# A change to a kernel

A Trainium2 kernel in raw Bass. Each change is traced through the code before it is run; then its result is given, and at the end why.

## The inputs

From the reference program:

~~~python
D_MODEL = 1024
BATCH = 1
SEQ = 512
DEPTH = 2
CHUNK = 64
MEM_LEN = 256
SGU_BLOCK = 128
A_GROUPS = 4
A_WIDTH = D_MODEL // 2
A_GROUP_DIM = A_WIDTH // A_GROUPS
POOL_WINDOWS = (2, 4, 8, 16)
B_WIDTH = D_MODEL // 2
B_GROUP_DIM = B_WIDTH // len(POOL_WINDOWS)
C_WIDTH = D_MODEL
CONV_K = 3
XATTN_HEADS = 4
XATTN_HEAD_DIM = D_MODEL // XATTN_HEADS
D_FF = ((8 * D_MODEL // 3 + 127) // 128) * 128
FFN_CONV_K = 3
LN_EPS = 1e-5
DEEPNORM_ALPHA = (2 * DEPTH) ** 0.25
DEEPNORM_BETA = (8 * DEPTH) ** -0.25
N_EVEN = (DEPTH + 1) // 2
N_ODD = DEPTH // 2
DEPTH_2 = 1
HEAD_DIM = 64
D_RWKV = 512
D_ATT = 512
D_MIX = D_RWKV + D_ATT
N_RWKV_HEADS = D_RWKV // HEAD_DIM
N_ATT_HEADS = D_ATT // HEAD_DIM
LORA_W = 64
LORA_A = 64
N_LEFT_CHUNKS = 8
BAND = (N_LEFT_CHUNKS + 1) * CHUNK
REL_CLIP = 128
N_REL = CHUNK + REL_CLIP
RMS_EPS = 1e-6
GN_EPS = 64e-5
D_SHIFT = 4 * D_RWKV + LORA_W + LORA_A
D_IN = D_SHIFT + 4 * D_ATT
_drawn_inputs = setup_inputs
def setup_inputs(seed=0):
    out = dict(first_inputs(seed))
    for name, value in second_inputs(seed + 1).items():
        if name != "x":
            out[name + "_2"] = value
    return out
def setup_inputs(seed=0):
    import zlib
    import numpy as np
    out = dict(_drawn_inputs(seed))
    spreads = {}
    factors = {'sgu_ln_g': 7.416,
     'sgu_ln_b': 8.0,
     'sgu_b': 2.964,
     'ffn_conv_b': 8.0,
     'b_ada_2': 4.616,
     'w2_2': 5.457,
     'k_k_2': 39.01,
     'k_a_2': 6.187,
     'lnx_g_2': 4.535,
     'lnx_b_2': 26.996,
     'q_norm_g_2': 8.0,
     'k_norm_g_2': 8.0,
     'rel_bias_2': 6.832}
    for name, (base, spread) in spreads.items():
        noise = np.random.default_rng([zlib.crc32(name.encode()), seed]).standard_normal(out[name].shape)
        drawn = base * np.exp(spread * noise) if base else spread * noise
        out[name] = jnp.asarray(drawn.astype(out[name].dtype))
    for name, factor in factors.items():
        out[name] = (out[name] * factor).astype(out[name].dtype)
    return out
~~~

## The kernel

This version passes the check below. Parts that the changes do not touch are left out, as marked.

~~~python
from contextlib import ExitStack
import concourse.bass as bass
from concourse import mybir
F = mybir.dt.float32
FR = mybir.dt.float32r
ALU = mybir.AluOpType
ACT = mybir.ActivationFunctionType
AX = mybir.AxisListType
P = 128
D = 1024
T = 512
DFF = 2816
ALPHA = 4.0 ** 0.25
NR = 4
NH = 5
# ... lines 16 to 27 left out
class Sig:
    def __init__(self, sem, step, engine, latest, counted):
        self.sem, self.step, self.engine, self.latest = sem, step, engine, latest
        self.counted, self.values, self.n = counted, {}, 0
    def up(self, *names):
        self.n += self.step
        for name in names:
            self.values[name] = self.n
        self.latest[self.engine] = (self.sem, self.n)
        return self.sem, self.step
    def at(self, name):
        return self.sem, 1 if self.counted is None else self.counted[name]
class Banks:
# ... lines 41 to 43 left out
    def take(self, name):
        i = self.idle.pop(0)
        self.former[name], self.holder[i], self.place[name] = self.holder.get(i), name, i
        return self.tiles[i]
    def back(self, *names):
        self.idle += [self.place[name] for name in names]
    def tile(self, name):
        return self.tiles[self.place[name]]
    def vacant(self, name):
        old = self.former[name]
        if old is None or self.counted is None:
            return []
        return [self.counted[old]]
    def empties(self, name, sig, *events):
        got = sig.up(*events)
        self.values[name] = (sig.sem, sig.n)
        return got
def build(nc, I, out):
    with ExitStack() as ctx:
# ... lines 63 to 72 left out
        SCR = sb("SCR", [P, 3136])
        CST = sb("CST", [P, 144])
        VEC = sb("VEC", [P, 384])
        SM = sb("SM", [P, 256])
# ... lines 77 to 82 left out
        VH, VL = [[sb(f"{name}{i}", [P, 2, 512]) for i in range(NH)] for name in ("VH", "VL")]
        LAST = sb("LAST", [P, 4096])
        PS = [ctx.enter_context(nc.psum_tensor(f"ps{i}", [P, 512], F)) for i in range(8)]
# ... lines 86 to 92 stand in the diff
        def semaphore(name):
            if name not in sems:
                sems[name] = ctx.enter_context(nc.semaphore(name))
            return sems[name]
        blank, counted = Blank(), None
        for engines in (None, nc):
            latest, sigs = {}, {}
            def sig(name, engine, step=1):
                if name not in sigs:
                    sigs[name] = Sig(semaphore(name), step, engine, latest, counted and counted[0][name])
# ... lines 103 to 109 stand in the diff
                counted = ({k: s.values for k, s in sigs.items()}, ps.values)
            else:
                block = ctx.enter_context(nc.Block())
                block.tensor(runs[0])
                block.vector(runs[1])
                block.scalar(runs[2])
# ... lines 116 to 122 stand in the diff
    stats = SM[:, 64:112].rearrange("p (t j s) -> p t j s", t=4, j=2)
    mv = SM[:, 112:120].rearrange("p (t s) -> p t s", s=2)
    vr, rs = SM[:, 120:124], SM[:, 124:128]
    def big(off, n, a=None):
        v = BIG[:, off:off + n]
        return v if a is None else v.rearrange("p (a b) -> p a b", a=a)
    def late(off, n, a=None):
        v = LATE[:, off:off + n] if off < 4096 else LAST[:, off - 4096:off - 4096 + n]
        return v if a is None else v.rearrange("p (a b) -> p a b", a=a)
    def k4(x):
        return x.rearrange("p (k n) -> p k n", k=4)
    vcol = {}
    for name, n in VEC_COLS:
        vcol[name] = sum(k for _, k in VEC_COLS[:len(vcol)])
# ... lines 137 to 211 left out
    n_in2, n_out2 = first["in2", "k"], first["out2", 0]
    raw_of = [i % NR for i in range(n_in2)] + [i % 3 for i in range(n_chunks - n_in2)]
    half_of = [(i + 1) % NH for i in range(n_in2)] + [i % 3 for i in range(n_out2 - n_in2)] + [0, 1, 2, 0, 1, 3, 4, 2]
    def before(places, i):
        return max((j for j in range(i) if places[j] == places[i]), default=None)
# ... lines 217 to 222 left out
    w_in = [sig(f"w_in{i}", "dma", 16) for i in range(NR)]
    w_hi, w_lo = sig("w_hi", "A"), sig("w_lo", "V")
    gemm, turn = sig("gemm", "PE"), sig("turn", "PE")
    x_hi, x_lo = sig("x_hi", "A"), sig("x_lo", "V")
    cst_in, vec_in = sig("cst_in", "dma", 16), sig("vec_in", "dma", 16)
    mem_in = [sig(f"mem_in{q}", "dma", 16) for q in range(2)]
    x_in = [sig(f"x_in{i}", "dma", 16) for i in range(5)]
# ... lines 230 to 237 stand in the diff
    mix_pe, mix_a, mix_v, mix_g = sig("mix_pe", "PE"), sig("mix_a", "A"), sig("mix_v", "V"), sig("mix_g", "G")
    xa_pe, xa_a, xa_v = sig("xa_pe", "PE"), sig("xa_a", "A"), sig("xa_v", "V")
    ffn_a, ffn_v = sig("ffn_a", "A"), sig("ffn_v", "V")
    ada_pe, ada_v, ada_g = sig("ada_pe", "PE"), sig("ada_v", "V"), sig("ada_g", "G")
    c_a = sig("c_act", "A")
    sum_in = {name: [sig(f"sum_{name}{g}", "dma", 16) for g in range(2)] for name in ("t1", "t2", "t3", "t4")}
    tok_out, tok_in = sig("tok_out", "dma", 16), [sig(f"tok_in{i}", "dma", 16) for i in range(3)]
    dn_a = sig("dn_a", "A")
    made = {"hi": 0, "lo": 0, "w": 0}
    def hi_to(e, n):
        while made["hi"] < min(n, n_chunks):
# ... lines 249 to 251 left out
            if before(half_of, i) is not None:
                e.wait_ge(*gemm.at(("used", before(half_of, i))))
            if half_of[i] > 2 and i >= n_out2:
                e.wait_ge(*x_lo.at(("y2", 7)))
            e.activation(halves_of(i)[0][:, :, 0:w], raw(i)[:, :, 0:w], ACT.Copy).then_inc(*w_hi.up(i))
# ... lines 257 to 266 left out
    def load_to(e, n):
        while made["w"] < min(n, n_chunks):
            i = made["w"]
            if before(raw_of, i) is not None:
                e.wait_ge(*w_lo.at(before(raw_of, i)))
# ... lines 272 to 288 left out
    def gemm_t(e, stage, nm, ntok=T, side=None, ready=None, order=(0, 1, 2, 3)):
        i0 = first[stage]
        bs = [ps.take((stage, m)) for m in range(nm)]
        for c in range(4):
            i = i0 + c
            wh, wl = halves_of(i)
            e.wait_ge(*w_lo.at(i))
            if ready and c == 0:
                for kt in range(2):
                    e.wait_ge(*ready(x_hi, kt))
                    for m in range(nm):
                        ms = slice(128 * m, 128 * m + 128)
                        if kt == 0:
                            for w in ps.vacant((stage, m)):
                                e.wait_ge(*w)
                        e.matmul(bs[m][:, 0:ntok], wh[:, kt, ms], XH[:, kt, 0:ntok], start=kt == 0, stop=False)
                        e.matmul(bs[m][:, 0:ntok], wl[:, kt, ms], XH[:, kt, 0:ntok], start=False, stop=False)
                    e.wait_ge(*ready(x_lo, kt))
                    for m in range(nm):
                        r = e.matmul(bs[m][:, 0:ntok], wh[:, kt, 128 * m:128 * m + 128], XL[:, kt, 0:ntok], start=False,
                                     stop=False)
                r.then_inc(*gemm.up(("used", i)))
                continue
            for m in range(nm):
                if c == 0:
                    for w in ps.vacant((stage, m)):
                        e.wait_ge(*w)
                for k in range(2):
                    kt = 2 * c + k
                    if ready and m == 0:
                        e.wait_ge(*ready(x_lo, kt))
                    ms = slice(128 * m, 128 * m + 128)
                    r = mm3(e, bs[m][:, 0:ntok], wh[:, k, ms], wl[:, k, ms], XH[:, kt, 0:ntok], XL[:, kt, 0:ntok],
                            kt == 0, kt == 7)
                    if kt == 7:
                        r.then_inc(*gemm.up((stage, m), *[("used", i)] * (m == nm - 1)))
                    elif m == nm - 1 and k == 1:
                        r.then_inc(*gemm.up(("used", i)))
                if side and m == 1:
                    side()
            if side:
                side()
        ps.back(*[(stage, m) for m in order[:nm]])
    def gemm_c(e, stage, nm, side=None, per=2, each=iter(())):
# ... lines 333 to 390 left out
            e.activation(VT[:, t, 256 * n:256 * n + 256], ps.tile(("kvv", l, n, t))[:, 0:256], ACT.Copy).then_inc(
                *ps.empties(("kvv", l, n, t), kv_out, ("v", l, n, t)))
    def gemm_late(e, stage, nm, turned, order=(0, 1, 2, 3), fill=None):
# ... lines 394 to 423 left out
    def gemm_n(e, stage, xs, nc4, nt=4, final=None, ready=None, side=None):
# ... lines 425 to 427 left out
        def part(c, t):
# ... lines 429 to 441 left out
            if c == nc4 - 1:
                r.then_inc(*gemm.up((stage, t), *[("used", i)] * (t == nt - 1)))
            elif t == nt - 1:
                r.then_inc(*gemm.up(("used", i)))
# ... lines 446 to 469 left out
    def turn_act(e, n, t, hi=XH, halves=(0, 1)):
        for q in halves:
            e.wait_ge(*turn.at((n, t, q)))
            e.activation(hi[:, 4 * q:4 * q + 4, 128 * t:128 * t + 128], k4(ps.tile((n, t, q))[:, :]),
                         ACT.Copy).then_inc(*x_hi.up((n, t, q)))
    def turn_dve(e, n, t, hi=XH, lo=XL, halves=(0, 1)):
        for q in halves:
            e.wait_ge(*x_hi.at((n, t, q)))
            e.tensor_tensor(lo[:, 4 * q:4 * q + 4, 128 * t:128 * t + 128], k4(ps.tile((n, t, q))[:, :]),
                            hi[:, 4 * q:4 * q + 4, 128 * t:128 * t + 128].bitcast(F),
# ... lines 480 to 486 stand in the diff
    vt = big(2048, 2048, 4)
    ca = SM[:, 188:196]
    cc = VEC[:, vcol["c"]:vcol["c"] + 8]
# ... lines 490 to 493 left out
    def x_hi_act(e, i):
        e.wait_ge(*x_in[i].at("x"))
        e.activation(XH[:, x_part(i), :], xt[:, x_part(i), :], ACT.Copy).then_inc(*x_hi.up(("x", i)))
# ... lines 497 to 500 left out
    def v0_hi_act(e, k):
        e.wait_ge(*v0_in[k].at("w"))
        e.activation(WH[half_of[0]][:, k, :], RAW[0][:, k, :], ACT.Copy).then_inc(*w_hi.up(("v0", k), *[0] * k))
# ... lines 504 to 509 left out
    def v_pe(e):
# ... lines 511 to 528 left out
        r.then_inc(*gemm.up(("used", i0)))
        for c in range(1, 4):
# ... lines 531 to 533 left out
            for t in range(4):
# ... lines 535 to 537 left out
                if c == 3:
                    r.then_inc(*gemm.up((n, t), *[("used", i0 + c)] * (t == 3)))
                elif t == 3:
                    r.then_inc(*gemm.up(("used", i0 + c)))
# ... lines 542 to 549 left out
    def start_act(e):
# ... lines 551 to 558 left out
        for q in range(2):
            e.wait_ge(*mem_in[q].at("mem"))
            e.activation(MH[:, mem_part(q), :], memt[:, mem_part(q), :], ACT.Copy).then_inc(*x_hi.up(("mem", q)))
# ... lines 562 to 566 left out
        for n in range(7):
            hi_to(e, first["kvk", 0, n] + NH)
# ... lines 569 to 577 stand in the diff
        for k in range(2):
            x_lo_dve(e, k)
# ... lines 580 to 585 left out
        for q in range(2):
            e.wait_ge(*x_hi.at(("mem", q)))
            e.tensor_tensor(ML[:, mem_part(q), :], memt[:, mem_part(q), :], MH[:, mem_part(q), :].bitcast(F),
# ... lines 589 to 598 left out
        e.wait_ge(*vec_in.at("vec"))
        e.wait_ge(*c_a.at("tanh"))
# ... lines 601 to 609 stand in the diff
    def start_pool(e):
        e.wait_ge(*mem_in[1].at("mem"))
        e.dma_start(lg, I["sgu_ln_g"][0].partition_broadcast(P)).then_inc(*mixw_in.up())
        e.dma_start(lb, I["sgu_ln_b"][0].partition_broadcast(P)).then_inc(*mixw_in.up())
        e.dma_start(wmT, I["sgu_w_t"]).then_inc(*mixw_in.up())
        e.dma_start(sgb, I["sgu_b"][0].partition_broadcast(P)).then_inc(*mixw_in.up())
        e.dma_start(pw, I["pool_w"][0].rearrange("g c d -> c g d")).then_inc(*mixw_in.up("mixw"))
        e.dma_start(VEC[:, :], I["vec"]).then_inc(*vec_in.up("vec"))
    def start_sync(e):
        xs_in, w = I["x_t"].rearrange("p (k n) -> p k n", n=T), I["ab_w_in"][4]
# ... lines 620 to 626 left out
        for q in range(2):
            load_to(e, NR + q)
            e.dma_start(memt[:, mem_part(q), :], I["mem_t"].rearrange("p (k n) -> p k n", n=256)[:, mem_part(q), :]).then_inc(
                *mem_in[q].up("mem"))
        load_to(e, NR + 4)
        e.dma_start(CST[:, :], I["cst"]).then_inc(*cst_in.up("cst"))
        load_to(e, first["ab", "u"] + 4)
        for t in range(4):
            e.dma_start(XR[:, t, :], I["x"][0][128 * t:128 * t + 128, :]).then_inc(*xr_in.up("x"))
# ... lines 636 to 662 left out
    def out_ln_pe(e, n, ready):
        def behind(t):
            e.wait_ge(*cst_in.at("cst"))
# ... lines 666 to 928 left out
    def cross_act(e, l, turned):
# ... lines 930 to 940 left out
        def keys(h):
# ... lines 942 to 946 left out
            e.activation(Kh[h], KT[:, 2 * h:2 * h + 2, :], ACT.Copy).then_inc(*xa_a.up(("kh", l, h)))
        def memory(h):
            c = slice(256 * h, 256 * h + 256)
            e.wait_ge(*kv_out.at(("v", l, h, 1)))
            e.activation(Vh[:, :, c], VT[:, :, c], ACT.Copy).then_inc(*xa_a.up(("vh", l, h, 0), ("vh", l, h, 1)))
        def memory_new(n):
            hi_to(e, first["kvv", l, n] + 2)
            for t in range(2):
                e.wait_ge(*gemm.at(("kvv", l, n, t)))
                e.activation(Vh[:, t, 256 * n:256 * n + 256], ps.tile(("kvv", l, n, t))[:, 0:256], ACT.Copy).then_inc(
# ... lines 957 to 960 left out
        for b in range(2):
            hi_to(e, first["q", l, b] + 4 + NH)
            for m in range(4):
                e.wait_ge(*gemm.at((("q", l, b), m)))
                e.activation(Qh[4 * b + m], ps.tile((("q", l, b), m))[:, :], ACT.Copy).then_inc(*xa_a.up(("qh", l, 4 * b + m)))
# ... lines 966 to 983 left out
        def turns(h):
            for mt in range(2):
# ... lines 986 to 988 left out
                e.activation(PTh[h % 2][:, mt, :], ps.tile(("pt", l, h, mt))[:, :], ACT.Copy).then_inc(
                    *xa_a.up(("pt", l, h, mt)))
        def values(h):
            for d in range(2):
                e.wait_ge(*xa_pe.at(("pv", l, h, d)))
                e.activation(XH[:, 2 * h + d, :], ps.tile(("pv", l, h, d))[:, :], ACT.Copy).then_inc(
# ... lines 995 to 1003 left out
        for h in range(1, 4):
            if h < 3:
# ... lines 1006 to 1013 stand in the diff
        def keys(h):
            e.wait_ge(*xa_a.at(("kh", l, h)))
            e.tensor_tensor(Kl[h], KT[:, 2 * h:2 * h + 2, :], Kh[h].bitcast(F), ALU.subtract).then_inc(*xa_v.up(("kl", l, h)))
        def memory(h):
            c = slice(256 * h, 256 * h + 256)
            e.wait_ge(*xa_a.at(("vh", l, h, 1)))
            e.tensor_tensor(Vl[:, :, c], VT[:, :, c], Vh[:, :, c].bitcast(F), ALU.subtract).then_inc(
                *xa_v.up(("vl", l, h, 0), ("vl", l, h, 1)))
        def memory_new(n):
            c = slice(256 * n, 256 * n + 256)
            for t in range(2):
                e.wait_ge(*xa_a.at(("vh", l, n, t)))
                e.tensor_tensor(Vl[:, t, c], ps.tile(("kvv", l, n, t))[:, 0:256], Vh[:, t, c].bitcast(F),
                                ALU.subtract).then_inc(*ps.empties(("kvv", l, n, t), xa_v, ("vl", l, n, t)))
# ... lines 1028 to 1074 left out
        scores(3)
        for h in range(1, 4):
            if h < 3:
# ... lines 1078 to 1085 stand in the diff
        return n * len(ADA) // 80
    def side_slots(engine):
        count = [0]
        def side():
            for step in range(ada_due(count[0]), ada_due(count[0] + 1)):
# ... lines 1091 to 1163 stand in the diff
            hi_to(e, first["kvk", 1, 1] + 1)
        turn_act(e, turned, 2)
        turn_act(e, turned, 3)
        if l == 0:
            keys_act(e, 1, 1)
        for nb in range(10):
# ... lines 1170 to 1183 left out
    def gate_act(e, l, nb, i):
# ... lines 1185 to 1189 left out
        e.activation(gp[i][:, 2:514], ps.tile(key)[:, :], ACT.Copy).then_inc(*ps.empties(key, ffn_a, ("g", l, j)))
    def gelu_act(e, l, nb, i):
        j = 2 * nb + i
        e.wait_ge(*ffn_v.at(("c", l, j)))
        e.activation(gc[i], gc[i], ACT.Gelu_apprx_tanh, bias=vec(f"fcb{l}", j)).then_inc(*ffn_a.up(("gelu", l, j)))
    def up_dve(e, l, turned):
        side = side_slots(ada_step_dve(e))
# ... lines 1197 to 1203 left out
        for nb in range(11):
# ... lines 1205 to 1242 left out
        e.tensor_tensor(hT[:, j, :], gc[i], ps.tile((("up", l, nb), i))[:, :], ALU.mult).then_inc(
            *ps.empties((("up", l, nb), i), ffn_v, ("h", l, j)))
# ... lines 1245 to 1252 left out
    def token_sums(e, l, k):
# ... lines 1254 to 1260 left out
        else:
            e.wait_ge(*gemm.at(("kvv", 1, 3, 1)))
# ... lines 1263 to 1265 left out
        e.tensor_tensor(a21, a21, a22, ALU.subtract).then_inc(*ffn_v.up(("s1", l, k)))
# ... lines 1267 to 1270 left out
    def token_out(e, l, k):
        pair_of, last = token_place(l)
        e.wait_ge(*ffn_v.at(("s", l, k)))
        e.dma_start(d_tok[l][k][:, 0:512], pair_of).then_inc(*tok_out.up())
        e.dma_start(d_tok[l][k][:, 512:768], last).then_inc(*tok_out.up((l, k)))
    def token_in(e, l, i):
        name, k = LOADED[i]
# ... lines 1278 to 1284 stand in the diff
        if name == "B":
            e.wait_ge(*tok_out.at((l, k)))
            e.dma_start(ring[i % 3], d_tok[l][k][:, 0:512]).then_inc(*tok_in[i % 3].up((l, i)))
        else:
            e.wait_ge(*tok_out.at((l, 10)))
            e.dma_start(ring[i % 3][:, 0:256 * pair(k)].rearrange("p (k n) -> p k n", n=256),
                        d_tok[l][2 * k:2 * k + pair(k), :, 512:768].rearrange("k p n -> p k n")).then_inc(
# ... lines 1292 to 1294 left out
    RINGED = [n for kind in ("AB", "D", "E") for n in range(2, 40) if ITEMS[n][0] in kind]
# ... lines 1296 to 1324 left out
    def item_hi(e, l, n):
        name, k = ITEMS[n]
        if n < 2:
            e.wait_ge(*(gemm.at(("kvv", 1, 3, 1)) if l else xa_pe.at(("pv", 0, 3, 1))))
# ... lines 1329 to 1333 left out
        else:
            e.wait_ge(*gemm.at(("used", first["ffn", l] + item_last(RINGED[RINGED.index(n) - 8]))))
        if name == "A":
            e.wait_ge(*ffn_v.at(("s1", l, k)))
        elif name in "BD":
# ... lines 1339 to 1342 left out
        e.activation(item_view(n, item_home(l, n)[0]), item_from(n), ACT.Copy).then_inc(*x_hi.up(("item", l, n)))
# ... lines 1344 to 1458 left out
    def down_act(e, l):
# ... lines 1460 to 1466 left out
        for s in range(34):
            if s == 20:
                for u in range(2):
                    e.wait_ge(*gemm.at(("down", l, 1, u)))
                    e.activation(U[u], ps.tile(("down", l, 1, u))[:, :], ACT.Copy).then_inc(
# ... lines 1472 to 1479 left out
        hi_to(e, n_in2)
        square_act(e, 0)
        xn_act(e, 0)
# ... lines 1483 to 1490 stand in the diff
        n, i0 = ("ffn", l), first["ffn", l]
        limit = n_in2 if l else n_chunks
        def x(t, j):
# ... lines 1494 to 1564 left out
                item_lo(e, l, m)
        row_end(0)
# ... lines 1567 to 1582 stand in the diff
            xn_dve(e, 3)
            return
# ... lines 1585 to 1595 left out
    s1, ss, rq = SM[:, 172:180], SM[:, 180:184], SM[:, 184:188]
    xn = big(0, 4096, 4)
    rms_a, rms_v, rms_g = sig("rms_a", "A"), sig("rms_v", "V"), sig("rms_g", "G")
    def square_act(e, t):
# ... lines 1600 to 1602 left out
        e.activation(SCR[:, 0:1024], XR[:, t, :], ACT.Square, accum_out=ss[:, t:t + 1]).then_inc(*rms_a.up(("sq", t)))
    def xn_act(e, t):
        e.wait_ge(*rms_g.at(t))
        e.activation(xn[:, t, :], XR[:, t, :], ACT.Copy, scale=rq[:, t:t + 1]).then_inc(*rms_a.up(("xn", t)))
    def xn_dve(e, t):
        e.wait_ge(*rms_g.at(t))
        e.tensor_scalar(xn[:, t, :], XR[:, t, :], rq[:, t:t + 1], None, ALU.mult).then_inc(*rms_v.up(("xn", t)))
# ... lines 1610 to 1613 left out
        e.tensor_tensor(rq[:, t:t + 1], ss[:, t:t + 1], nhalf[:, 0:1], ALU.pow).then_inc(*rms_g.up(t))
    def early_pool(e):
# ... lines 1616 to 1626 stand in the diff
        return x.rearrange("p (a b) -> p a b", a=4)
    def flat(x):
        return x[:, :, :].rearrange("p a b -> p (a b)")
    h_pe, h_a, h_v = sig("h_pe", "PE"), sig("h_a", "A"), sig("h_v", "V")
    p2_pe, p2_a, p2_v, p2_g = sig("p2_pe", "PE"), sig("p2_a", "A"), sig("p2_v", "V"), sig("p2_g", "G")
    at_pe, at_a, at_v, at_g = sig("at_pe", "PE"), sig("at_a", "A"), sig("at_v", "V"), sig("at_g", "G")
    spx, spg, spb = sig("spill_x", "dma", 16), sig("spill_g", "dma", 16), sig("spill_b", "dma", 16)
    back_x, back_y = sig("back_x", "dma", 16), sig("back_y", "dma", 16)
    cb_in, sm_in = sig("cb_in", "dma", 16), sig("sm_in", "dma", 16)
    hs = [SCR[:, 512 * i:512 * i + 512] for i in range(4)]
    R, K, Vt = v4(B[4]), v4(B[5]), v4(L[0])
    GS = [SCR[:, 1536 + 512 * i:2048 + 512 * i] for i in range(3)]
# ... lines 1639 to 1656 stand in the diff
        for t in range(4):
            e.wait_ge(*(rms_a if t < 2 else rms_v).at(("xn", t)))
            for k in range(8):
                if t == 0:
                    for w in ps.vacant(("h", k)):
                        e.wait_ge(*w)
                for _ in range(1 + again.get((t, k), 0)):
                    r = e.transpose(ps.tile(("h", k))[:, 128 * t:128 * t + 128], xn[:, t, 128 * k:128 * k + 128], ident)
# ... lines 1665 to 1678 stand in the diff
        def affine(k):
            e.wait_ge(*h_pe.at(k))
            if k >= 4:
                e.wait_ge(*x_lo.at(("h2", k - 4)))
            e.activation(hs[k % 4], ps.tile(("h", k))[:, :], ACT.Identity, scale=s1[:, k:k + 1],
                         bias=mod[:, k:k + 1]).then_inc(*ps.empties(("h", k), h_a, k))
        for k in range(8):
# ... lines 1686 to 1688 left out
            e.activation(XH[:, k, :], hs[k % 4], ACT.Copy).then_inc(*x_hi.up(("h2", k)))
            if k == 1:
                hi_to(e, n_in2 + 3)
    def h_rows_dve(e):
# ... lines 1693 to 1699 stand in the diff
            e.wait_ge(*h_pe.at(k))
            if k >= 4:
                e.wait_ge(*x_lo.at(("h2", k - 4)))
            e.tensor_scalar(hs[k % 4], ps.tile(("h", k))[:, :], s1[:, k:k + 1], mod[:, k:k + 1], ALU.mult,
# ... lines 1704 to 1736 left out
    def norm_qk_act(e, i):
        for n in range(12):
            if n < 4:
# ... lines 1740 to 1745 left out
                e.wait_ge(*p2_a.at(("qkv", i, n)))
# ... lines 1747 to 1841 left out
    def att_act_run(e):
# ... lines 1843 to 1849 left out
        def turned(k):
# ... lines 1851 to 1854 left out
            e.activation(PTa[h % 2][:, 0:q + 1, 128 * q:128 * q + 128],
                         ps.tile(("ap", k))[:, 0:128 * (q + 1)].rearrange("p (m n) -> p m n", n=128),
                         ACT.Copy).then_inc(*ps.empties(("ap", k), at_a, ("ap", k)))
        yield from att_turns(scores, nothing, turned, nothing)
    def att_dve_run(e):
        def scores(n):
            i = n % 8
            for k in (n, n + 1):
# ... lines 1863 to 1866 left out
                if k < 4:
                    e.wait_ge(*p2_g.at("bias"))
# ... lines 1869 to 1873 left out
                if lo:
                    e.tensor_scalar(s[:, 0:lo], b[:, 0:lo], 0.125, bias(h, 0, 1), ALU.mult, ALU.add).then_inc(*at_v.up())
# ... lines 1876 to 1888 left out
        def values(j):
# ... lines 1890 to 1894 left out
            e.wait_ge(*p2_v.at(("ag", j)))
            e.scalar_tensor_tensor(out=sga[j], in0=sga[j], scalar=0.5, in1=ps.tile(("av", j))[:, :], op0=ALU.mult,
# ... lines 1897 to 1905 stand in the diff
    omu = SM[:, 64:81]
    HOME = {name: [x[:, m, :] for m in range(4)] for name, x in (("r", R), ("k", K), ("v", Vt))}
# ... lines 1908 to 1910 left out
    PER = {"r": 2, "v": 2}
    QKV = {"aq": (0, qtok), "ak": (1, ktok), "av": (2, va)}
    def shift_act(e, name, m):
        j, key = MU[name] + m, (("in2", name), m)
        e.wait_ge(*p2_v.at("omu"))
# ... lines 1916 to 1918 left out
        e.activation(HOME[name][m], ps.tile(key)[:, :], ACT.Copy, scale=omu[:, j:j + 1]).then_inc(
            *p2_a.up(("shift", name, m)))
    def shift_dve(e, name, m):
        o, key = HOME[name][m][:, 1:512], (("in2", name), m)
        e.wait_ge(*p2_a.at(("shift", name, m)))
        e.scalar_tensor_tensor(out=o, in0=ps.tile(key)[:, 0:511], scalar=vec("mu", MU[name] + m), in1=o, op0=ALU.mult,
                               op1=ALU.add).then_inc(*ps.empties(key, p2_v, (name, m)))
    def side_of(name, run, norm, late, closing):
# ... lines 1927 to 1933 left out
        def side():
# ... lines 1935 to 1944 left out
    def dense_pe(e, run, norm, late, closing):
# ... lines 1946 to 1950 left out
        for name in BESIDE:
            side = side_of(name, run, norm, late, closing)
# ... lines 1953 to 1956 left out
    def silu_act(e, m):
        if m:
            e.wait_ge(*p2_v.at(("gated", m - 1)))
        e.wait_ge(*p2_v.at(("g", m)))
        e.activation(GS[2], GS[m % 2], ACT.Tanh, scale=0.5).then_inc(*p2_a.up(("g", m)))
    def silu_dve(e, m):
        e.wait_ge(*p2_a.at(("g", m)))
# ... lines 1964 to 1999 left out
    def dense_act(e, run, norm, late, closing):
# ... lines 2001 to 2009 left out
        for name in BESIDE:
            side, per = side_of(name, run, norm, late, closing), PER.get(name, 4)
# ... lines 2012 to 2026 left out
    def dense_dve(e, run, norm, late, closing):
# ... lines 2028 to 2038 left out
        for name in BESIDE:
            side, per = side_of(name, run, norm, late, closing), PER.get(name, 4)
# ... lines 2041 to 2055 left out
    def dense_pool(e, run, norm, late, closing):
        next(run)
        for name in BESIDE:
            side = side_of(name, run, norm, late, closing)
# ... lines 2060 to 2135 left out
    def prep_act(e):
# ... lines 2137 to 2142 left out
        for mp in range(2):
# ... lines 2144 to 2146 left out
            for m in (2 * mp, 2 * mp + 1):
                for half, dst in ((0, LW), (1, TA)):
                    e.wait_ge(*pr_pe.at(("lora", m, half)))
                    e.activation(dst[:, m, :], ps.tile(("lora", m, half))[:, :], ACT.Tanh, scale=0.5,
                                 bias=hv[:, 4 * half + m:4 * half + m + 1]).then_inc(
# ... lines 2152 to 2155 left out
        for m in range(4):
            e.wait_ge(*pr_a.at(("lora", m, 1)))
            e.activation(X0[:, m, :], TA[:, m, :], ACT.Identity, scale=hka[:, m:m + 1],
                         bias=oka[:, m:m + 1]).then_inc(*pr_a.up(("x0", m)))
# ... lines 2160 to 2285 left out
    def b3(key, at=0, n=4):
# ... lines 2287 to 2293 left out
    def places(lv):
# ... lines 2295 to 2537 left out
            e.tensor_tensor(Y0[t][pp, 0:256], Y0[t][pp, 0:256], ps.tile(("by", c))[pp, 0:256], ALU.add).then_inc(*st_v.up())
            e.tensor_tensor(Y0[t][pp, 256:512], Y0[t][pp, 256:512], ps.tile(("by", c))[other, 256:512],
                            ALU.add).then_inc(*ps.empties(("by", c), st_v, ("y", c)))
# ... lines 2541 to 2713 left out
    def second_pe(e):
        late = behind(4, att_pe_run(e))
# ... lines 2716 to 2727 left out
    def second_act(e):
        late = behind(4, att_act_run(e))
# ... lines 2730 to 2746 left out
    def second_dve(e):
        late = behind(4, att_dve_run(e))
# ... lines 2749 to 2834 left out
    def gpsimd(e):
        e.memset(one, 1.0).then_inc(*ada_g.up("one"))
        start_pool(e)
        ab_pool(e)
        for l in range(2):
            for name, after, g, b in (("mix", "xa", "ln_xa_g", "ln_xa_b"), ("xa", "ffn", "ln_ffn_g", "ln_ffn_b"),
# ... lines 2841 to 2865 left out
                if k < 2:
                    e.wait_ge(*ln_v.at(((name, l), 3)))
                    load_gb(e, (after, k), I[g][k], I[b][k])
# ... lines 2869 to 2872 left out
        second_pool(e)
    def sync(e):
# ... lines 2875 to 2881 stand in the diff
            for c in range(4):
# ... lines 2883 to 2890 stand in the diff
        for m in range(4):
            load_to(e, first["in2", "g"] + m + 7)
# ... lines 2893 to 2916 left out
    up = inputs["ffn_w_up"].reshape(2, 4, 2, P, 2, 11, 256).transpose(0, 5, 1, 3, 2, 4, 6)
# ... lines 2918 to 2935 left out
def constants():
    import numpy as np
    cst = np.zeros((128, 144), np.float32)
# ... lines 2939 to 2944 left out
    cb = np.zeros((128, 1312), np.float32)
    cb[:, 0:64] = s < q
    cb[:, 64:128] = s <= q
    cb[:, 128:192] = level(s, q, 1)
    cb[:, 192:256] = level(q, s, 1) | (s == q)
    for i in range(1, 6):
        cb[:, 192 + 64 * i:256 + 64 * i] = level(s, q, 1 << i) | (s == q)
    cb[:, 576:640] = s == q
    cb[:, 640:768] = t[:, None] // 64 == t[None, :] // 64
    for m in range(4):
        for p in range(2):
            cb[64 * p:64 * p + 64, 768 + 8 * m + 2 * m + p] = 1
# ... lines 2957 to 2963 stand in the diff
    from concourse import mybir as _mybir
    from concourse.bass_utils import run_bass_kernel_spmd as _run
    nc = _bacc.Bacc("TRN2", target_bir_lowering=False, num_devices=1)
    arrays, I = {}, {}
    for name in _INS:
        arrays[name] = _np.ascontiguousarray(inputs[name])
    inputs = {name: _np.asarray(a) for name, a in inputs.items()}
    arrays.update(panels_of(inputs))
    arrays["x_t"] = panels(inputs["x"][0].T, T, 0).reshape(4, P, 1024).transpose(1, 0, 2).reshape(P, 8 * T)
    arrays["mem_t"] = panels(inputs["mem"][0].T, 256, 0).transpose(1, 0, 2).reshape(P, 2048)
# ... lines 2974 to 2980 stand in the diff
    o = nc.dram_tensor("out0", (1, 512, 1024), F, kind="ExternalOutput").ap()
    build(nc, I, o)
    r = _run(nc, [arrays], core_ids=[0])
    return r.results[0]["out0"]
~~~

## The check

Each version is built for the chip and then run in the instruction-level simulator with its race detector on. The run must end, and the outputs must be finite and agree with the reference within bounds. A version can fail by a data race, a semaphore race, a deadlock, NaN or inf, wrong values, a read of memory that it has not written, or a refusal by the build. The simulator fills memory that was never written with NaN and refuses most reads of bytes that still belong to an earlier tile.

## Change 1, to the kernel above

~~~diff
--- before.py
+++ after.py
@@ -86,7 +86,6 @@
         d_x = nc.dram_tensor("spill_x", (P, 4096), F, kind="Internal").ap()
         d_g = nc.dram_tensor("spill_g", (P, 2048), F, kind="Internal").ap()
         d_b = nc.dram_tensor("spill_b", (P, 2048), F, kind="Internal").ap()
-        d_rel = nc.dram_tensor("rel_padded", (8, 384), F, kind="Internal").ap()
         d_sum = [nc.dram_tensor(f"weight_sums{l}", (11, P, 4, 512), F, kind="Internal").ap() for l in range(2)]
         d_tok = [nc.dram_tensor(f"token_sums{l}", (11, P, 768), F, kind="Internal").ap() for l in range(2)]
         sems = {}
@@ -103,7 +102,7 @@
                 return sigs[name]
             ps = Banks(PS, counted and counted[1])
             runs = programs(nc, I, out, sig, ps, latest, XR, XH, XL, RAW, WH, WL, VH, VL, MH, ML, GB, BIG, BIGR, LATE, LATER, LAST, SCR, SCRR,
-                            CST, VEC, SM, d_x, d_g, d_b, d_rel, d_sum, d_tok)
+                            CST, VEC, SM, d_x, d_g, d_b, d_sum, d_tok)
             if engines is None:
                 for run in runs:
                     run(blank)
@@ -116,7 +115,7 @@
                 block.gpsimd(runs[3])
                 block.sync(runs[4])
 def programs(nc, I, out, sig, ps, latest, XR, XH, XL, RAW, WH, WL, VH, VL, MH, ML, GB, BIG, BIGR, LATE, LATER, LAST, SCR, SCRR, CST,
-             VEC, SM, d_x, d_g, d_b, d_rel, d_sum, d_tok):
+             VEC, SM, d_x, d_g, d_b, d_sum, d_tok):
     ident = CST[:, 0:128]
     invc = CST[:, 128:144]
     nhalf = SM[:, 0:32]
@@ -230,8 +229,8 @@
     v0_in = [sig(f"v0_in{k}", "dma", 16) for k in range(2)]
     xr_in = sig("xr_in", "dma", 16)
     gb_in, mixw_in = sig("gb_in", "dma", 16), sig("mixw_in", "dma", 16)
-    rel_in, rel_out, early_in = [sig(n, "dma", 16) for n in ("rel_in", "rel_out", "early_in")]
-    ada_in = [sig(f"ada_in{i}", "dma", 16) for i in range(4)]
+    early_in, bias_in = sig("early_in", "dma", 16), sig("bias_in", "dma", 16)
+    ada_in = [sig(f"ada_in{i}", "dma", 16) for i in range(3)]
     kv_out = sig("kv_out", "A")
     start_v = sig("start_v", "V")
     ln_v, ln_g = sig("ln_v", "V"), sig("ln_g", "G")
@@ -480,7 +479,6 @@
                             ALU.subtract).then_inc(*ps.empties((n, t, q), x_lo, (n, t, q)))
     xt, memt, zero = big(0, 4096, 8), big(7264, 2048, 8), big(9312, 256)
     KT, VT = late(0, 2048, 8), late(2048, 2048, 2)
-    rp = big(11500, 384)[0:8, :]
     wmT = big(9824, 512, 4)
     lg, lb = SCR[:, 0:512], SCR[:, 512:1024]
     sgb, pw = big(10336, 512, 4), big(10848, 512, 4)
@@ -569,9 +567,6 @@
             keys_act(e, 0, n)
         e.wait_ge(*vec_in.at("vec"))
         e.activation(ca, cc, ACT.Tanh, scale=0.5).then_inc(*c_a.up("tanh"))
-        e.dma_start(rp[:, 127:319], I["rel_rev"]).then_inc(*rel_in.up("rel"))
-        e.wait_ge(*start_v.at("rel"))
-        e.dma_start(d_rel, rp).then_inc(*rel_out.up("rel"))
     def start_dve(e):
         e.memset(zero, 0.0).then_inc(*start_v.up("zero"))
         e.memset(nhalf, -0.5).then_inc(*start_v.up("nhalf"))
@@ -601,9 +596,6 @@
         e.tensor_scalar(ca, ca, 0.5, 0.5, ALU.mult, ALU.add).then_inc(*start_v.up("half"))
         e.wait_ge(*start_v.at("half"))
         e.tensor_tensor(ca, ca, cc, ALU.mult).then_inc(*start_v.up("silu"))
-        e.wait_ge(*rel_in.at("rel"))
-        e.tensor_copy(rp[:, 0:127], rp[:, 127:128].broadcast_to([8, 127])).then_inc(*start_v.up())
-        e.tensor_copy(rp[:, 319:384], rp[:, 318:319].broadcast_to([8, 65])).then_inc(*start_v.up("rel"))
     def load_gb(e, name, g, b):
         e.dma_start(GB[:, 0:D], g.partition_broadcast(P)).then_inc(*gb_in.up())
         e.dma_start(GB[:, 1024:1024 + D], b.partition_broadcast(P)).then_inc(*gb_in.up(name))
@@ -1006,8 +998,6 @@
                 turns(h + 1)
             values(h)
     def cross_dve(e, l, turned):
-        if l == 0:
-            e.wait_ge(*rel_out.at("rel"))
         lo_to(e, first["kvk", l, 6 if l else 7] + 1)
         turn_dve(e, turned, 2)
         turn_dve(e, turned, 3)
@@ -1078,8 +1068,9 @@
                 turns(h + 1)
             values(h)
     mod = SM[:, 148:172]
-    ada = [late(1024 * i, 1024, 2) for i in range(4)]
-    accs = [SCR[:, 2056:2568]] * 5 + [ada[0][:, 0, :]]
+    ada = [late(1024 * i, 1024, 2) for i in range(3)]
+    ada_slot = [a % 3 for a in range(23)] + [0]
+    accs = [late(at, 512) for at in (7168, 7680, 3072, 3584)] + [SCR[:, 2056:2568], ada[2][:, 0, :]]
     one = SM[:, 56:57]
     ADA = [(nb, k) for nb in range(6) for k in range(12)]
     def ada_due(n):
@@ -1091,73 +1082,58 @@
                 engine(*ADA[step])
             count[0] += 1
         return side
-    def ada_step_pe(e):
-        def step(nb, k):
-            if nb > 3:
-                return
-            if k == 10:
-                b = ps.take(("ada", nb))
-                for w in ps.vacant(("ada", nb)):
-                    e.wait_ge(*w)
-                e.wait_ge(*ada_g.at("one"))
-                ada_sums(e, nb, b, 0)
-            elif k == 11:
-                ps.back(("ada", nb))
-        return step
     def ada_sums(e, nb, b, at):
         e.wait_ge(*ada_v.at(("acc", nb, 7)))
         for m in range(4):
             r = e.matmul(b[:, at + m:at + m + 1], accs[nb][:, 128 * m:128 * m + 128], one, start=True, stop=True)
         r.then_inc(*ada_pe.up(nb))
-    def ada_gate_pe(e):
-        b = ps.take(("ada", 4))
-        for w in ps.vacant(("ada", 4)):
+    def ada_mod_pe(e, *blocks):
+        at = blocks[0]
+        b = ps.take(("ada", at))
+        for w in ps.vacant(("ada", at)):
             e.wait_ge(*w)
-        for nb in (4, 5):
-            ada_sums(e, nb, b, 4 * nb - 16)
-        ps.back(("ada", 4))
-    def ada_gate_dve(e):
-        e.wait_ge(*ada_pe.at(5))
-        e.tensor_tensor(mod[:, 16:24], VEC[:, vcol["ba"] + 16:vcol["ba"] + 24], ps.tile(("ada", 4))[:, 0:8],
-                        ALU.add).then_inc(*ps.empties(("ada", 4), ada_v, ("mod", 5)))
+        e.wait_ge(*ada_g.at("one"))
+        for nb in blocks:
+            ada_sums(e, nb, b, 4 * (nb - at))
+        ps.back(("ada", at))
+    def ada_mod_dve(e, *blocks):
+        at, n = blocks[0], 4 * len(blocks)
+        e.wait_ge(*ada_pe.at(blocks[-1]))
+        e.tensor_tensor(mod[:, 4 * at:4 * at + n], VEC[:, vcol["ba"] + 4 * at:vcol["ba"] + 4 * at + n],
+                        ps.tile(("ada", at))[:, 0:n], ALU.add).then_inc(*ps.empties(("ada", at), ada_v, ("mod", blocks[-1])))
     def ada_step_dve(e):
         def step(nb, k):
             a, acc = 4 * nb + k // 2, accs[nb]
             if k == 0:
                 if nb == 0:
                     e.wait_ge(*xa_a.at(("e", 1, 3, 1)))
-                elif nb < 5:
-                    e.wait_ge(*ada_pe.at(nb - 1))
-                e.wait_ge(*ada_in[a % 4].at(a))
+                    e.wait_ge(*gemm.at(("kvv", 1, 3, 1)))
+                e.wait_ge(*ada_in[ada_slot[a]].at(a))
                 e.wait_ge(*start_v.at("silu"))
-                e.tensor_scalar(acc, ada[a % 4][:, 0, :], ca[:, 0:1], None, ALU.mult).then_inc(*ada_v.up(("acc", nb, 0)))
+                e.tensor_scalar(acc, ada[ada_slot[a]][:, 0, :], ca[:, 0:1], None, ALU.mult).then_inc(*ada_v.up(("acc", nb, 0)))
             elif k < 8:
-                e.wait_ge(*ada_in[a % 4].at(a))
+                e.wait_ge(*ada_in[ada_slot[a]].at(a))
                 e.wait_ge(*ada_v.at(("acc", nb, k - 1)))
-                e.scalar_tensor_tensor(out=acc, in0=ada[a % 4][:, k % 2, :], scalar=ca[:, k:k + 1], in1=acc, op0=ALU.mult,
+                e.scalar_tensor_tensor(out=acc, in0=ada[ada_slot[a]][:, k % 2, :], scalar=ca[:, k:k + 1], in1=acc, op0=ALU.mult,
                                        op1=ALU.add).then_inc(*ada_v.up(("acc", nb, k)))
-            elif k == 11 and nb < 4:
-                e.wait_ge(*ada_pe.at(nb))
-                e.tensor_tensor(mod[:, 4 * nb:4 * nb + 4], VEC[:, vcol["ba"] + 4 * nb:vcol["ba"] + 4 * nb + 4],
-                                ps.tile(("ada", nb))[:, 0:4], ALU.add).then_inc(*ps.empties(("ada", nb), ada_v, ("mod", nb)))
         return step
     def ada_load(e, a):
-        if a < 4:
+        old = before(ada_slot, a)
+        if old is None:
             e.wait_ge(*xa_pe.at(("pv", 1, 3, 1)))
         else:
-            e.wait_ge(*ada_v.at(("acc", (a - 4) // 4, 2 * (a % 4) + 1)))
-        e.dma_start(ada[a % 4], I["w_ada_2"][a].rearrange("p (k n) -> p k n", n=512)).then_inc(
-            *ada_in[a % 4].up(a))
+            e.wait_ge(*ada_v.at(("acc", old // 4, 2 * (old % 4) + 1)))
+        e.dma_start(ada[ada_slot[a]], I["w_ada_2"][a].rearrange("p (k n) -> p k n", n=512)).then_inc(
+            *ada_in[ada_slot[a]].up(a))
     hT = big(0, 11264, 22)
     gp = [SCR[:, 514 * i:514 * i + 514] for i in range(2)]
     gc = [SCR[:, 1028 + 512 * i:1540 + 512 * i] for i in range(2)]
     def up_pe(e, l, turned):
-        side = side_slots(ada_step_pe(e)) if l else None
         if l == 0:
             keys_pe(e, 1, 0)
         gemm_late(e, ("up", l, 0), 4, turned, (2, 0, 3, 1), None if l else lambda: keys_pe(e, 1, 1))
         for nb in range(1, 11):
-            gemm_t(e, ("up", l, nb), 4, side=side, order=(2, 0, 3, 1) if nb < 10 else (2, 3))
+            gemm_t(e, ("up", l, nb), 4, order=(2, 0, 3, 1) if nb < 10 else (2, 3))
     def up_act(e, l, turned):
         if l == 0:
             keys_act(e, 1, 0)
@@ -1278,7 +1254,6 @@
         if i >= 3:
             e.wait_ge(*x_lo.at(("item", l, ITEMS.index(LOADED[i - 3]))))
         elif l == 0:
-            e.wait_ge(*rel_out.at("rel"))
             e.wait_ge(*xa_pe.at(("pv", 0, 3, 1)))
         else:
             e.wait_ge(*xa_pe.at(("pv", 1, 3, 1)))
@@ -1483,8 +1458,6 @@
         hi_to(e, n_in2 + 2)
         square_act(e, 1)
         square_act(e, 2)
-        for m in (0, 1, 3):
-            bias_act(e, m)
         xn_act(e, 1)
         square_act(e, 3)
     def down_dve(e, l):
@@ -1567,16 +1540,16 @@
         lo_to(e, i0 + 35 + NH)
         row(1)
         if l:
-            e.wait_ge(*ada_v.at(("mod", 3)))
-            e.scalar_tensor_tensor(out=s1, in0=mod[:, 8:16], scalar=1.0, in1=VEC[:, vcol["ng"]:vcol["ng"] + 8],
-                                   op0=ALU.add, op1=ALU.mult).then_inc(*rms_v.up("s1"))
             for t in range(2, 4):
                 row(t)
                 if t == 2:
                     row_end(1)
                 else:
-                    bias_dve(e, 2)
-                    ada_gate_dve(e)
+                    ada_mod_dve(e, 0, 1, 2, 3)
+                    ada_mod_dve(e, 4, 5)
+                    e.wait_ge(*ada_v.at(("mod", 3)))
+                    e.scalar_tensor_tensor(out=s1, in0=mod[:, 8:16], scalar=1.0, in1=VEC[:, vcol["ng"]:vcol["ng"] + 8],
+                                           op0=ALU.add, op1=ALU.mult).then_inc(*rms_v.up("s1"))
                 row_end(t)
             lo_to(e, n_in2 + 1)
             xn_dve(e, 2)
@@ -1616,11 +1589,7 @@
         e.wait_ge(*gemm.at(("used", first["ffn", 1] + 3)))
         e.wait_ge(*x_lo.at(("item", 1, ITEMS.index(("D", 3)))))
         e.dma_start(w2a2[0:64, :], I["w2_2"][0]).then_inc(*early_in.up())
-        e.dma_start(w2a2[64:128, :], I["a2_2"][0]).then_inc(*early_in.up())
-        e.wait_ge(*rel_out.at("rel"))
-        e.dma_start(L[3].rearrange("p (h k) -> p h k", h=8),
-                    bass.AP(tensor=d_rel.tensor, offset=0, ap=[[1, 128], [384, 8], [1, 256]])).then_inc(*early_in.up())
-        e.dma_start(exch, I["cstd"]).then_inc(*early_in.up("early"))
+        e.dma_start(w2a2[64:128, :], I["a2_2"][0]).then_inc(*early_in.up("early"))
     B = [big(2048 * i, 2048) for i in range(6)]
     L = [late(2048 * i, 2048) for i in range(4)]
     def v4(x):
@@ -1639,18 +1608,12 @@
     wd, w2a2 = L[2][:, 0:512], L[2][:, 512:1024]
     qtok, ktok = [L[3][:, 512 * t:512 * t + 512] for t in range(4)], [VL[3 + t // 2][:, t % 2, :] for t in range(4)]
     va, sga = ktok, [L[0][:, 0:512], L[0][:, 512:1024], RAW[3][:, 0, :], RAW[3][:, 1, :]]
-    exch = SCR[:, 2600:2728]
     def bias(h, at, to):
         return flat(VH[3 + h // 4])[:, 256 * (h % 4) + at:256 * (h % 4) + to]
     def h_rows_pe(e):
         e.wait_ge(*early_in.at("early"))
-        for m in range(4):
-            b = ps.take(("bias", m))
-            for w in ps.vacant(("bias", m)):
-                e.wait_ge(*w)
-            e.matmul(b[:, :], exch, L[3][:, 512 * m:512 * m + 512], start=True, stop=True).then_inc(*p2_pe.up(("bias", m)))
-        ps.back(*[("bias", m) for m in range(4)])
-        ada_gate_pe(e)
+        ada_mod_pe(e, 0, 1, 2, 3)
+        ada_mod_pe(e, 4, 5)
         for k in range(8):
             ps.take(("h", k))
         again = {(1, 7): 6, (3, 7): 10}
@@ -1665,14 +1628,6 @@
                 if t == 3:
                     r.then_inc(*h_pe.up(k))
         ps.back(*[("h", k) for k in range(8)])
-    def bias_act(e, m):
-        e.wait_ge(*p2_pe.at(("bias", m)))
-        e.activation(VH[3 + m // 2][:, m % 2, :], ps.tile(("bias", m))[:, :], ACT.Copy).then_inc(
-            *ps.empties(("bias", m), p2_a, ("bias", m)))
-    def bias_dve(e, m):
-        e.wait_ge(*p2_pe.at(("bias", m)))
-        e.tensor_copy(VH[3 + m // 2][:, m % 2, :], ps.tile(("bias", m))[:, :]).then_inc(
-            *ps.empties(("bias", m), p2_v, ("bias", m)))
     def h_rows_act(e):
         e.dma_start(d_x, XR[:, :, :].rearrange("p a b -> p (a b)")).then_inc(*spx.up("x"))
         e.wait_ge(*rms_v.at("s1"))
@@ -1693,7 +1648,6 @@
         def low(k):
             e.wait_ge(*x_hi.at(("h2", k)))
             e.tensor_tensor(XL[:, k, :], hs[k % 4], XH[:, k, :].bitcast(F), ALU.subtract).then_inc(*x_lo.up(("h2", k)))
-        e.wait_ge(*rel_out.at("rel"))
         e.wait_ge(*rms_v.at("s1"))
         e.wait_ge(*rms_a.at(("sq", 3)))
         def affine(k):
@@ -1897,9 +1851,11 @@
                                    op1=ALU.mult).then_inc(*ps.empties(("av", j), at_v, ("y", j)))
         yield from att_turns(scores, normed, nothing, values)
     def mask_pool(e):
-        e.wait_ge(*p2_a.at(("bias", 3)))
-        e.wait_ge(*p2_v.at(("bias", 2)))
+        e.wait_ge(*gemm.at(("used", n_in2 - 1)))
         for i in range(2):
+            e.dma_start(VH[3 + i][:, :, :], I["bias_t"].rearrange("p (i a n) -> p i a n", i=2, a=2)[:, i]).then_inc(*bias_in.up(i))
+        for i in range(2):
+            e.wait_ge(*bias_in.at(i))
             e.memset(VH[3 + i][0:64, :, :].rearrange("p a (b k) -> p (a b) k", k=256)[:, :, 192:256],
                      -1e30).then_inc(*p2_g.up("bias"))
     MU = {"r": 0, "k": 4, "v": 8, "g": 12, "w": 16}
@@ -2875,7 +2831,7 @@
         ahead = NH + NR
         start_sync(e)
         load_to(e, first["up", 1, 0] + ahead)
-        for a in range(4):
+        for a in range(3):
             ada_load(e, a)
         slot = 0
         for nb in range(1, 11):
@@ -2883,8 +2839,9 @@
                 for half in range(2):
                     for step in range(ada_due(slot), ada_due(slot + 1)):
                         b, k = ADA[step]
-                        if k < 8 and k % 2 and 4 * b + k // 2 + 4 < 24:
-                            ada_load(e, 4 * b + k // 2 + 4)
+                        a = 4 * b + k // 2
+                        if k < 8 and k % 2 and a in (*range(20), 21):
+                            ada_load(e, min(a + 3, 23))
                     slot += 1
                     if half == 0:
                         load_to(e, first["up", 1, nb] + c + 1 + ahead)
@@ -2957,7 +2914,11 @@
             cb[2 * m + p, 800 + 128 * m + 64 * p:800 + 128 * m + 64 * p + 64] = 1
     cc = np.ones(512, np.float32)
     cc[0::64] = 0
-    return {"cst": cst, "cstb": cb, "cstc": cc, "cstd": np.ascontiguousarray(np.eye(128, dtype=np.float32)[::-1])}
+    return {"cst": cst, "cstb": cb, "cstc": cc}
+def bias_of(rel):
+    import numpy as np
+    places = np.clip(254 - 127 + np.arange(128)[:, None] - np.arange(256)[None, :] + 64, 0, 191)
+    return np.ascontiguousarray(rel[:, places].transpose(1, 0, 2).reshape(128, 2048))
 def kernel(**inputs):
     import numpy as _np
     import concourse.bacc as _bacc
@@ -2974,7 +2935,7 @@
     arrays.update({name: _np.ascontiguousarray(arrays[name]) for name in ("x_t", "mem_t")})
     arrays["sgu_w_t"] = _np.ascontiguousarray(inputs["sgu_w"][0].transpose(2, 0, 1))
     arrays["vec"] = columns_of(inputs)
-    arrays["rel_rev"] = _np.ascontiguousarray(inputs["rel_bias_2"][0, :, ::-1])
+    arrays["bias_t"] = bias_of(inputs["rel_bias_2"][0])
     arrays.update(constants())
     for name, a in arrays.items():
         I[name] = nc.dram_tensor(name, a.shape, _mybir.dt.from_np(a.dtype), kind="ExternalInput").ap()
~~~

### Trace

1. The diff in order.
- `d_rel`, its parameter and `rp` go; `rel_in`/`rel_out` go; `bias_in` (one DMA semaphore) arrives; `ada_in` shrinks from 4 to 3.
- `start_act`, `start_dve`, `cross_dve`, `token_in` and `h_rows_dve` lose rel steps or `rel_out` waits.
- `ada` has 3 slots; `ada_slot` and `accs` are new places in LATE, LAST, SCR and `ada[2]`.
- `ada_step_pe`, `ada_gate_*` become `ada_mod_pe`/`ada_mod_dve`; `up_pe` loses its side work.
- `down_act` loses `bias_act`; `down_dve` moves `s1` after two `ada_mod_dve` calls.
- `early_pool` loses the L[3] and `exch` loads; `h_rows_pe` loses the bias matmuls.
- `mask_pool` loads `VH[3]`, `VH[4]` by DMA, then memsets.
- `sync` issues loads by a new rule; the host makes `bias_t`, and `cstd` and `rel_rev` go.

2. Are the host bias values the old ones? Before, `rp[x]` held reversed rel at 127..318 with clamped ends, so `rp[x] = rel[clip(318 - x, 0, 191)]`. The load gave row q column k `rp[q + k]`, and `exch` turned q into 127 - p. That is `rel[clip(191 + p - k)]`. The new index is 254 - 127 + 64 + p - k = 191 + p - k, clipped to 0..191. The transpose gives p, h, k, so head h sits at column 256h. `VH[3 + i]` takes 1024 columns, heads 4i..4i+3, which is what `bias(h, at, to)` reads. Values agree.

3. Do the three ada slots rotate correctly? Slots are a % 3 for 0..22, and 23 goes to slot 0. Initial loads are 0, 1, 2. After odd k with a = 0 the call is `ada_load(e, 3)`, whose `before` is 0, waiting on acc (0, 1). A middle trip, a = 10, loads 13 into slot 1, waiting on acc (2, 5), the second half of panel 10. At the end a = 19 loads 22 (slot 1), a = 20 loads nothing, and a = 21 loads min(24, 23) = 23 into slot 0, waiting on acc (5, 3), the last use of 21. Every panel is loaded once, after its predecessor's last read.

4. Does `accs[5] = ada[2][:, 0, :]` destroy live data? Panel 20 has slot 20 % 3 = 2. Step k = 0 scales `ada[2][:, 0, :]` onto itself element by element; k = 1 reads `ada[2][:, 1, :]`. Panels 21, 22, 23 use slots 0, 1, 0, so slot 2 is never reloaded.

5. Do the other accumulators collide? `late(7168)` and `late(7680)` are LAST 3072..4095; `late(3072)` and `late(3584)` are the second half of VT, above `ada[2]`, which ends at 3071. The first step waits on `xa_a` ("e", 1, 3, 1) and on gemm ("kvv", 1, 3, 1). The remaining early load on view writes `w2a2 = L[2][:, 512:1024]`, LAST 512..1023, which is disjoint. The L[3] load that would have overwritten 7168 onward is removed. The FFN item homes stand in lines left out, so they are not judged.

6. Is the PSUM work for `mod` ordered? `ada_mod_pe(e, 0, 1, 2, 3)` takes one bank and writes columns 0..15, each matmul start and stop; nothing accumulates, so cleared bits do no harm. `ada_sums` waits on acc (nb, 7) and the call waits on `one`. `ada_mod_dve` waits `ada_pe.at(3)`, after the last matmul into that bank, and releases it through `ps.empties`. The second call does the same for columns 0..7 with `ada_pe.at(5)`. Keys ("ada", 0) and ("ada", 4) match on both engines. ("mod", 3) is recorded before `s1` waits for it, and `s1` now follows on the same queue with a semaphore wait.

7. Can PE and DVE block each other there? PE reaches `h_rows_pe` after the down stage; DVE reaches `ada_mod_dve` after `row(3)`. Transposes into the two ada banks wait for the DVE release, and DVE waits only for the ada matmuls, which precede them. No cycle is visible. Dropping the `rel_out` waits matters only where they guarded `rp` in BIG (11500..11883); `rp` and its reader are gone.

8. Is the target of the new bias DMA free? `mask_pool` waits gemm ("used", n_in2 - 1). Panels below n_in2 use halves (i + 1) % 5, those after use i % 3 until the final output panels, so `VH[3]` and `VH[4]` are idle by then. The panel's PE use follows the w_lo wait, so the DVE reads are behind it too. The DMA is issued from GpSimd, so even a cast to a float32r tile would be allowed.

9. Does each wait in `mask_pool` prove its own DMA? Lines: both loads are issued first, `.then_inc(*bias_in.up(i))`, giving 16 for i = 0 and 32 for i = 1, on one semaphore. Then `e.wait_ge(*bias_in.at(i))` waits for 16 before the memset of `VH[3][0:64, ...]`, and for 32 before that of `VH[4]`. Nothing stands between the two `dma_start` lines, so both are in flight when the wait for 16 runs. The Trainium skill's DMA page states that a DMA's 16 increments come from engines that finish independently, and that with two DMAs in flight on one semaphore the lower wait can pass on the later one's increments. So 16 may be, for example, 10 from load 0 and 6 from load 1.

10. Does anything else order load 0 before memset 0? Both come from the Pool queue, but the same page says DMAs through one engine are not ordered in writing, and the full count is the only proof. The memset could then be overwritten by a late bias row. The wait for 32 covers both loads and closes the second memset only.

11. Is this the printed code's habit? `mem_in`, `x_in` and `v0_in` give each separately awaited load its own semaphore; `mixw_in` and `early_in` share one but name only the last value. `tok_out` is awaited at middle values, but whether later stores are then in flight stands in lines left out. The wait at 16 on `bias_in` is thus unprotected.

12. Weighing: bias values, slot rotation and mod sums hold on the printed lines. The defect is in `mask_pool`: a wait for 16 that increments of either load can meet. It is present on every schedule as an ambiguity, even if timing lets the data land. The forecast is a semaphore race at that wait; the data race on `VH[3]` is the same cause, met behind it. The remaining doubt is whether the detector treats one queue's increments as ordered.

Verdict before the run: it fails with a semaphore race (chance of passing: 24 in 100).

### Result

The version failed with a semaphore race.

~~~text
SemaphoreRace: Pool (I-17721) waits for semaphore $125 bias_in >= 16, which can be met by Pool (I-17718) (incremented it to 16) and also by Pool (I-17719) (incremented it to 32): on hardware the wait may pass after either.
~~~

## Trying a fix

Step 9 names this fault. The message's $125 `bias_in` >= 16 is the Pool wait before the memset of `VH[3]`; I-17718 and I-17719 are the two loads, counted to 16 and 32. Each load needs its own semaphore.

~~~diff
--- before.py
+++ after.py
@@ -230,5 +230,5 @@
     xr_in = sig("xr_in", "dma", 16)
     gb_in, mixw_in = sig("gb_in", "dma", 16), sig("mixw_in", "dma", 16)
-    early_in, bias_in = sig("early_in", "dma", 16), sig("bias_in", "dma", 16)
+    early_in, bias_in = sig("early_in", "dma", 16), [sig(f"bias_in{i}", "dma", 16) for i in range(2)]
     ada_in = [sig(f"ada_in{i}", "dma", 16) for i in range(3)]
     kv_out = sig("kv_out", "A")
@@ -1854,7 +1854,7 @@
         e.wait_ge(*gemm.at(("used", n_in2 - 1)))
         for i in range(2):
-            e.dma_start(VH[3 + i][:, :, :], I["bias_t"].rearrange("p (i a n) -> p i a n", i=2, a=2)[:, i]).then_inc(*bias_in.up(i))
+            e.dma_start(VH[3 + i][:, :, :], I["bias_t"].rearrange("p (i a n) -> p i a n", i=2, a=2)[:, i]).then_inc(*bias_in[i].up(i))
         for i in range(2):
-            e.wait_ge(*bias_in.at(i))
+            e.wait_ge(*bias_in[i].at(i))
             e.memset(VH[3 + i][0:64, :, :].rearrange("p a (b k) -> p (a b) k", k=256)[:, :, 192:256],
                      -1e30).then_inc(*p2_g.up("bias"))
~~~

Each semaphore now receives 16 from one load alone, so each wait proves the load its memset follows, and `p2_g` "bias" names the second memset's count. One semaphore more is used, still fewer than before the change. The remaining risk is a fault hidden behind the first, mainly the longer life of the accumulators against item homes in lines left out. That risk weighs less than the closed race. Chance of passing: 80 in 100.

The patched version passed the check.

The pass confirms that two semaphores, each raised by one load and awaited at 16, remove the race; the patched version was not run on a chip. It cures the fault, and both loads may still be in flight together, so it gives up only one more semaphore. A semaphore for each load is not the only cure, though the try says that each load needs one: waiting for the first load before issuing the second would also do, at the cost of that overlap, and so would waiting for 32 before both memsets. The hidden fault that the forecast feared did not appear.

## Why change 1 failed

The rule that decides the case is in the Trainium skill's DMA page: with two DMAs in flight on one semaphore, a wait for the lower value can pass on the later one's engine completions before the earlier has landed. Before the change no DMA wrote these tiles at this point: `bias_act` and `bias_dve` did, and `mask_pool` waited for `p2_a` and `p2_v`.

A chip could be harmed too: the page reports stale data from this pattern in one test program on trn2. Here the memset of `VH[3][0:64, ...]` could run early and late bias data replace the -1e30 mask. That consequence is not run.

The trace in hindsight. The forecast before the first run was right. Step 9 decided it, and step 10 rightly adds that sharing the Pool queue gives no order of landing. Recounted, the index 191 + p - k, the slots (19 loads 22, 21 loads 23), and the LATE and LAST offsets hold.

The result settles step 12's doubt whether the detector treats one queue's increments as ordered: for these two loads it does not. The patched version keeps the rest of the change, so steps 2 to 8 meet no objection in the simulator. Step 5 left the FFN item homes open, and step 11 `tok_out`, as left-out lines.

To carry over. When several DMAs raise one semaphore, check each wait for an increment that it does not count. Such an increment is safe if it is ordered after the wait, or after the increments that the wait counts. If it is ordered after neither, the wait proves no particular load has landed: wait for the total, add the missing order, or give each separately awaited DMA its own semaphore.
